# A change to a kernel

A Trainium2 kernel in raw Bass. Each change is traced through the code before it is run; then its result is given, and at the end why.

## The inputs

From the reference program:

~~~python
D_MODEL = 2048
BATCH = 1
SEQ = 256
DEPTH = 2
CHUNK = 64
Q_BLOCK = 128
N_MIXERS = 2
RMS_EPS = 1e-6
NEG_INF = -1e30
MLA_HEADS = 16
MLA_Q_RANK = 512
MLA_KV_RANK = 512
MLA_NOPE = 128
MLA_ROPE = 64
MLA_V = 128
MLA_QK = MLA_NOPE + MLA_ROPE
MLA_IN = MLA_Q_RANK + MLA_KV_RANK + MLA_ROPE
ROPE_THETA = 10000.0
FOX_HEADS = 16
FOX_HEAD_DIM = D_MODEL // FOX_HEADS
FOX_IN = 4 * D_MODEL + FOX_HEADS
PEER_HEADS = 8
PEER_N_KEYS = 128
PEER_N_EXPERTS = PEER_N_KEYS * PEER_N_KEYS
PEER_D_KEY = 256
PEER_D_HALF = PEER_D_KEY // 2
PEER_TOPK = 16
PEER_TOKEN_BLOCK = 128
kernel_name = 'hybrid_mla_fox_peer_streaming_encoder'
_drawn_inputs = setup_inputs
def setup_inputs(seed: int = 0) -> dict:
    key = jax.random.key(seed)
    ks = jax.random.split(key, 24)
    f32 = jnp.float32
    n_a = (DEPTH + N_MIXERS - 1) // N_MIXERS
    n_b = DEPTH // N_MIXERS
    def nrm(k, shape, scale):
        return jax.random.normal(k, shape, f32) * scale
    def gain(k, shape):
        return 1.0 + 0.02 * jax.random.normal(k, shape, f32)
    x = jax.random.normal(ks[0], (BATCH, SEQ, D_MODEL), f32)
    start = jax.random.randint(ks[1], (BATCH, 1), 0, 8 * SEQ, dtype=jnp.int32)
    positions = (start + jnp.arange(SEQ, dtype=jnp.int32)[None, :]).astype(jnp.int32)
    fox_b_f = jnp.linspace(1.0, 6.0, FOX_HEADS, dtype=f32)[None, :] + 0.1 * jax.random.normal(ks[15], (n_b, FOX_HEADS), f32)
    return {
        'x': x,
        'positions': positions,
        'norm_mix_g': gain(ks[2], (DEPTH, D_MODEL)),
        'norm_ffn_g': gain(ks[3], (DEPTH, D_MODEL)),
        'mla_w_in': nrm(ks[4], (n_a, D_MODEL, MLA_IN), D_MODEL ** -0.5),
        'mla_g_qa': gain(ks[5], (n_a, MLA_Q_RANK)),
        'mla_w_qb': nrm(ks[6], (n_a, MLA_Q_RANK, MLA_HEADS * MLA_QK), MLA_Q_RANK ** -0.5),
        'mla_g_kva': gain(ks[7], (n_a, MLA_KV_RANK)),
        'mla_w_kvb': nrm(ks[8], (n_a, MLA_KV_RANK, MLA_HEADS * (MLA_NOPE + MLA_V)), MLA_KV_RANK ** -0.5),
        'mla_g_q': gain(ks[9], (n_a, MLA_QK)),
        'mla_g_k': gain(ks[10], (n_a, MLA_QK)),
        'mla_w_o': nrm(ks[11], (n_a, MLA_HEADS * MLA_V, D_MODEL), (MLA_HEADS * MLA_V) ** -0.5),
        'fox_w_in': nrm(ks[12], (n_b, D_MODEL, FOX_IN), D_MODEL ** -0.5),
        'fox_b_f': fox_b_f,
        'fox_g_q': gain(ks[13], (n_b, FOX_HEAD_DIM)),
        'fox_g_k': gain(ks[14], (n_b, FOX_HEAD_DIM)),
        'fox_w_o': nrm(ks[16], (n_b, D_MODEL, D_MODEL), D_MODEL ** -0.5),
        'peer_w_q': nrm(ks[17], (DEPTH, D_MODEL, PEER_HEADS * PEER_D_KEY), D_MODEL ** -0.5),
        'peer_sub_keys': nrm(ks[18], (DEPTH, 2, PEER_N_KEYS, PEER_D_HALF), PEER_D_HALF ** -0.5),
        'peer_u': nrm(ks[19], (DEPTH, PEER_N_EXPERTS, D_MODEL), D_MODEL ** -0.5),
        'peer_v': nrm(ks[20], (DEPTH, PEER_N_EXPERTS, D_MODEL), PEER_HEADS ** -0.5),
    }
def setup_inputs(seed=0):
    import zlib
    import numpy as np
    out = dict(_drawn_inputs(seed))
    spreads = {}
    factors = {'mla_g_qa': 2.809, 'mla_g_q': 2.806, 'mla_g_k': 2.916, 'fox_g_q': 5.53, 'fox_g_k': 5.787}
    for name, (base, spread) in spreads.items():
        noise = np.random.default_rng([zlib.crc32(name.encode()), seed]).standard_normal(out[name].shape)
        drawn = base * np.exp(spread * noise) if base else spread * noise
        out[name] = jnp.asarray(drawn.astype(out[name].dtype))
    for name, factor in factors.items():
        out[name] = (out[name] * factor).astype(out[name].dtype)
    return out
~~~

## The kernel

This version passes the check below. Parts that the changes do not touch are left out, as marked.

~~~python
from contextlib import ExitStack
import numpy as np
import concourse.bass as bass
from concourse import mybir
ALU = mybir.AluOpType
ACT = mybir.ActivationFunctionType
AX_X = mybir.AxisListType.X
F32 = mybir.dt.float32
I32 = mybir.dt.int32
U32 = mybir.dt.uint32
F32R = mybir.dt.float32r
P = 128
NB = 2
T = NB * P
D = 2048
KC = D // P
TILE = 512
# ... lines 18 to 28 left out
PHEADS, KEYS, TOPK = 8, 128, 16
RING = 4
# ... lines 31 to 40 left out
PQ_TILES = 4
# ... lines 42 to 49 left out
WIDE = 2 * TILE
# ... lines 51 to 58 left out
OUT_BANKS = (3, 5)
# ... lines 60 to 65 left out
        self.sem, self.n = sem, n
# ... lines 67 to 76 left out
        self.eng, self.sem, self.base, self.n = eng, sem, 0, 0
# ... lines 78 to 88 left out
def rows_view(w):
    return w.rearrange("(k p) n -> p k n", p=P)
def hybrid_encoder(nc, x, positions, norm_mix_g, norm_ffn_g, mla_w_in, mla_g_qa, mla_w_qb, mla_g_kva,
                   mla_w_kvb, mla_g_q, mla_g_k, mla_w_o, fox_w_in, fox_b_f, fox_g_q, fox_g_k, fox_w_o,
                   peer_w_q, peer_sub_keys, peer_u, peer_v, inv_freq, out):
    with ExitStack() as ctx:
        def sb(name, shape, dt=F32):
            return ctx.enter_context(nc.sbuf_tensor(name, shape, dt))
# ... lines 97 to 101 left out
        def sem(name):
            return ctx.enter_context(nc.semaphore(name))
        resid = sb("resid", [P, NB, D])
        normed, normed_at = sb_and_place("normed", [P, NB, D])
        normedT, normedT_at = sb_and_place("normedT", [P, KC, T])
# ... lines 107 to 111 left out
        x_high = parts_over("x_high", normedT_at, [KC, T])
        other = parts_over("other", normed_at, [KC, T])
        attn_lows = parts_over("attn_lows", share_at, [KC, T])
        room, room_at = sb_and_place("room", [P, 2 * RING * D])
# ... lines 116 to 151 left out
        scores = share[:, 0:D]
        peer_qT = share[:, D:D + 2 * T].rearrange("p (c t) -> p c t", c=2)
        scores_ahead = share[:, D:2 * D]
        ident = sb("ident", [P, P])
        mask_mla = sb("mask_mla", [P, T])
        decayT = mask_mla
        mask_fox = sb("mask_fox", [P, T])
        upto = sb("upto", [P, T])
        iota = sb("iota", [P, TOPK])
        inv_row = sb("inv_row", [P, HALF])
        pos_i = sb("pos_i", [P, NB], I32)
        pos_f = sb("pos_f", [P, NB])
        trig = sb("trig", [P, 2 * NB * ROPE])
        cos2 = trig[:, 0:NB * ROPE].rearrange("p (b r) -> p b r", b=NB)
        sin2 = trig[:, NB * ROPE:2 * NB * ROPE].rearrange("p (b r) -> p b r", b=NB)
        w_forget = trig[:, :].rearrange("p (k n) -> p k n", k=KC)
        g_qa, g_kva = share[:, 0:Q_RANK], share[:, Q_RANK:Q_RANK + KV_RANK]
# ... lines 169 to 174 stand in the diff
        k_rot = sb("k_rot", [P, NB, ROPE])
        fl = k_rot[:, :, :].rearrange("p b r -> p (b r)")[:, 0:6 * HEADS].rearrange("p (m h) -> p m h", m=6)
        keysT = sb("keysT", [P, 4, KEYS])
        stat = sb("stat", [P, 96])
        n_sum, n_root, n_inv = stat[:, 0:2], stat[:, 2:4], stat[:, 4:6]
# ... lines 180 to 184 left out
        pick = sb("pick", [P, 2, KEYS])
        work = sb("work", [P, 2 * TOPK, TOPK])
        work_flat = work[:, :, :].rearrange("p a b -> p (a b)")
        pick_flat = pick[:, :, :].rearrange("p c n -> p (c n)")
# ... lines 189 to 191 left out
        top_s = sb("top_s", [P, 2, TOPK])
        top_i = sb("top_i", [P, 2, TOPK], U32)
        top_if = sb("top_if", [P, 2, TOPK])
        cand = sb("cand", [P, TOPK * TOPK])
        best = sb("best", [P, TOPK])
        best_pos = sb("best_pos", [P, TOPK], U32)
        pair = sb("pair", [P, 2, TOPK], U32)
        pair_f = sb("pair_f", [P, 2 * TOPK])
        key_f = sb("key_f", [P, 2 * TOPK])
        soft = sb("soft", [P, 4])
        soft_e = sb("soft_e", [P, TOPK])
        gates = sb("gates", [P, 2, TOPK])
        index = sb("index", [P, 2, TOPK], U32)
        dots = sb("dots", [P, RING])
# ... lines 206 to 211 stand in the diff
        def keep(n):
            kept_at[0] += n
            return kept[:, kept_at[0] - n:kept_at[0]]
        past_kT = keep(HEADS * P).rearrange("p (h t) -> p h t", h=HEADS)
        past_v = keep(D)
# ... lines 217 to 222 left out
        assert kept_at[0] <= KC * TILE
        b_scores = (scores_ahead, scores)
# ... lines 225 to 228 left out
        psum = ctx.enter_context(nc.psum_tensor("psum", [P, 8, TILE], F32))
        def gbank(half, b):
            return psum[:, 2 * half + b, :]
# ... lines 232 to 244 left out
        dve_steps, act_steps = sem("dve_steps"), sem("act_steps")
        w_full = [sem(f"w_full{i}") for i in range(2)]
        w_used = [sem(f"w_used{i}") for i in range(2)]
        g_full = [sem(f"g_full{i}") for i in range(2)]
# ... lines 249 to 254 stand in the diff
        unit_high, unit_low, unit_used = sem("unit_high"), sem("unit_low"), sem("unit_used")
        forget_loaded = sem("forget_loaded")
        stage_full = [sem(f"stage_full{r}") for r in range(STAGES)]
        stage_used = sem("stage_used")
# ... lines 259 to 267 left out
        pq_full = [sem(f"pq_full{r}") for r in range(PQ_TILES)]
        axpy_done, queried = sem("axpy_done"), sem("queried")
        ht_full, ht_done, ht_low = sem("ht_full"), sem("ht_done"), sem("ht_low")
# ... lines 271 to 277 left out
        o_added = sem("o_added")
        query_full, query_done, match_full, match_done = (
            sem(n) for n in ("query_full", "query_done", "match_full", "match_done"))
# ... lines 281 to 283 left out
        pick_ready, pick_used = sem("pick_ready"), sem("pick_used")
        best_ready, exp_ready, gate_ready, index_ready = (
            sem(n) for n in ("best_ready", "exp_ready", "gate_ready", "index_ready"))
        u_full = [sem(f"u_full{r}") for r in range(RING)]
        v_full = [sem(f"v_full{r}") for r in range(RING)]
# ... lines 289 to 291 left out
        class Attn:
            def __init__(self, layer, nh, tiles, w0, g0):
# ... lines 294 to 299 left out
                def ev(name, n):
                    return Events(sem(f"{name}{layer}"), n)
# ... lines 302 to 324 left out
        S_IN = 0
        S_O0 = S_IN + 2
# ... lines 327 to 330 left out
        S_O, G_O = (S_O0,), (G_O0,)
# ... lines 332 to 346 left out
        def psum_tile(n):
            m = n + (G_IN if n < S_O0 else G_O0 - S_O0)
            return m % 2, m // 2
# ... lines 350 to 363 left out
        def _(sp):
            def load_tile(half, number, parts):
                sp.wait_ge(w_used[half], number + 1)
                assert len(parts) == 4
                for dst, src in parts:
                    sp.dma_start(dst, src).then_inc(w_full[half], 16)
# ... lines 370 to 373 left out
            def load_gains(p, g):
                sp.dma_start(gain_row, g.broadcast_to([P, D])).then_inc(gains_loaded, 16)
            for b in range(NB):
                sp.dma_start(resid[:, b, :], x[0, b * P:(b + 1) * P, :]).then_inc(x_loaded[b], 16)
            load_gains(0, norm_mix_g[0:1, :])
            def load_quarters(n, i, w, cols, width=TILE, free=False):
                for q in range(4):
                    if not free:
                        if q < 3:
                            sp.wait_ge(unit_used, 3 * (n + 2 * i - 1) + q + 1)
                        else:
                            half, number = psum_tile_before(n, i)
                            sp.wait_ge(g_full[half], 2 * number + 2)
                    sp.dma_start(values(q, width), w[:, 4 * q:4 * q + 4, cols]).then_inc(unit_full[q], 16)
            def all_used(n):
                half, number = psum_tile(n)
                sp.wait_ge(g_full[half], 2 * number + 2)
            def halves_used(n):
                for half in range(2):
                    sp.wait_ge(w_used[half], n // 2 + 1)
            def small_operands():
                count = 0
                for dst, src in (
# ... lines 397 to 403 left out
                    (g_qrope[:, :], mla_g_q[0:1, NOPE:MLA_QK].broadcast_to([P, ROPE])),
                    (g_krope[:, :], mla_g_k[0:1, NOPE:MLA_QK].broadcast_to([P, ROPE])),
                    (g_qa[:, :], mla_g_qa.broadcast_to([P, Q_RANK])),
                    (g_kva[:, :], mla_g_kva.broadcast_to([P, KV_RANK])),
                    (b_f[:, :], fox_b_f.broadcast_to([P, HEADS])),
                    (keys_n[:, :, :], peer_sub_keys.rearrange("l c n d -> n (l c) d")),
                ):
                    sp.dma_start(dst, src).then_inc(small_loaded, 16)
                    count += 1
                assert count == N_SMALL
            w_in = rows_view(mla_w_in[0])
            sp.dma_start(rope_w, w_in[:, :, Q_RANK + KV_RANK:Q_RANK + KV_RANK + ROPE]).then_inc(rope_loaded, 16)
            for t in range(2):
# ... lines 417 to 422 stand in the diff
                for t, (w, n) in enumerate(((w_qb, 2 * MLA_QK), (w_kvb, 2 * (NOPE + VDIM)))):
                    half, number = mla.w(g, t)
                    load_tile(half, number, quarters(half, w, bass.ds(g * n, n), n))
            halves_used(W_PQ0)
            w = rows_view(mla_w_o[0])
            with sp.Fori(0, 2) as i:
                for t in range(2):
# ... lines 430 to 440 stand in the diff
                                 w[:, 4 * q:4 * q + 4, h * 2 * P:(h + 1) * 2 * P]).then_inc(pq_full[r], 16)
# ... lines 442 to 448 stand in the diff
                    sp.wait_ge(stage_used, n - STAGES + 1)
                return n % STAGES
            def stage_gain(job, m, g):
                r = staged(job, m)
                sp.dma_start(stage[:, r].rearrange("p c n -> p (c n)"),
                             g.broadcast_to([P, D])).then_inc(stage_full[r], 16)
            def stage_wide(job, m, w, e, c0):
                r = staged(job, m)
                sp.dma_start(wide(r), w[:, 2 * e:2 * e + 2, c0:c0 + WIDE]).then_inc(stage_full[r], 16)
            ow, qw = rows_view(fox_w_o[0]), rows_view(peer_w_q[1])
# ... lines 459 to 470 left out
            for b in range(NB):
                sp.wait_ge(peer_added, NB + b + 1)
                sp.dma_start(out[0, b * P:(b + 1) * P, :], resid[:, b, :]).then_inc(stored, 16)
            sp.wait_ge(stored, 16 * NB)
        @block.gpsimd
        def _(pool):
# ... lines 477 to 503 left out
            def low_parts_looped(n0, tiles):
                with pool.Fori(0, tiles) as i:
                    low_parts([n0 + i])
            u_table, v_table = (a.rearrange("l n d -> (l n) d") for a in (peer_u, peer_v))
            def gather_u(n):
                number, s, r = n // SLOTS, n % SLOTS, n % RING
                if s == 0:
                    pool.wait_ge(index_ready, number + 1)
                if n >= RING:
                    pool.wait_ge(dot_done, n - RING + 1)
                pool.indirect_dma_start(u_ring[:, r, :], None, u_table,
                                        bass.IndirectOffsetOnAxis(index[:, number % 2, s:s + 1], 0)
# ... lines 516 to 521 stand in the diff
                pool.indirect_dma_start(v_ring[:, r, :], None, v_table,
                                        bass.IndirectOffsetOnAxis(index[:, number % 2, s:s + 1], 0)
                                        ).then_inc(v_full[r], 16)
            pool.wait_ge(unit_high, 1)
# ... lines 526 to 530 left out
            low_parts_looped(S_O0, 4)
# ... lines 532 to 539 left out
        def _(pe):
            for s in (*w_used,):
                pe.sem_inc(s, 1)
            def transpose(dst, src, k=P):
                return pe.transpose(dst, src, ident[0:k, 0:k])
# ... lines 545 to 553 stand in the diff
                    last.then_inc(ht_full, 1)
            def norm_transposes(p):
                for b in range(NB):
                    block_transposes(p, b)
                pe.wait_ge(ht_low, 8 * (p // 2 + 1))
            def split_gemm(n, i, width, high, low, chunks_ready=None, steps=()):
                gh, gn = psum_tile_at(n, i)
                for q in range(4):
                    pe.wait_ge(unit_low, 4 * (n + 2 * i) + q + 1)
                    if chunks_ready is not None:
                        pe.wait_ge(attn_low, chunks_ready + q + 1)
                    for b in range(NB):
                        if q == 0:
                            pe.wait_ge(evac[gh], 2 * gn + b + 1)
                        for c in range(4):
                            k = 4 * q + c
                            rows = slice(b * P, (b + 1) * P)
                            dst = gbank(gh, b)[:, 0:width]
                            pe.matmul(dst, high[:, k, rows], w_high[:, k, 0:width], start=k == 0, stop=False)
                            pe.matmul(dst, high[:, k, rows], w_low[:, k, 0:width], start=False, stop=False)
                            last = pe.matmul(dst, low[:, k, rows], w_high[:, k, 0:width],
                                             start=False, stop=k == KC - 1)
                        if q == 3:
                            last.then_inc(g_full[gh], 1)
                        elif b == NB - 1:
                            last.then_inc(unit_used, 1)
                        if steps:
                            steps.pop(0)()
# ... lines 582 to 602 left out
            def latent():
# ... lines 604 to 611 left out
                split_gemm(S_IN + 1, 0, KV_RANK, x_high, other,
                           steps=[lambda: None] * 5 + [lambda: turned(0, 0), lambda: turned(0, 1)])
# ... lines 614 to 629 left out
            def attention(at, g):
# ... lines 631 to 657 left out
                def values(j):
# ... lines 659 to 661 left out
                    if j == 0:
                        for t in range(at.tiles - 2, at.tiles):
                            gh, gn = at.g(g, t)
                            pe.wait_ge(evac[gh], 2 * gn + 4)
# ... lines 666 to 683 left out
            def mla_products(g, t):
                (wh, wn), (gh, gn) = mla.w(g, t), mla.g(g, t)
                n = (2 * MLA_QK, 2 * (NOPE + VDIM))[t]
                def piece(b, ks):
                    if ks[0] == 0:
                        pe.wait_ge(w_full[wh], 64 * (wn + 1))
                        pe.wait_ge(evac[gh], 2 * gn + b + 1)
# ... lines 691 to 693 left out
                    if ks[-1] == RC - 1:
                        last.then_inc(g_full[gh], 1)
                return [lambda b=b, ks=ks: piece(b, ks)
                        for b in range(NB) for ks in (range(0, RC // 2), range(RC // 2, RC))]
            def release(g, t):
                (wh, wn), (gh, gn) = mla.w(g, t), mla.g(g, t)
                pe.wait_ge(g_full[gh], 2 * gn + 2)
                pe.sem_inc(w_used[wh], 1)
            def mla_groups():
# ... lines 703 to 711 left out
                with pe.Fori(0, mla.groups - 1) as g:
# ... lines 713 to 716 left out
                    steps, kv = attention(mla, g), mla_products(g + 1, 1)
                    for i, step in enumerate(steps):
# ... lines 719 to 721 left out
                        run(kv[i:i + 1])
                for kind in range(2):
                    qk_transposes(mla, mla.groups - 1, kind, [])
                release(mla.groups - 1, 1)
# ... lines 726 to 739 stand in the diff
                                     normedT[:, k, :], start=k == 0, stop=k == KC - 1)
                if s % 4 == 3:
                    last.then_inc(query_full, 1)
            def match(h):
                pe.wait_ge(query_full, 2 * h + 2)
                pe.sem_inc(queried, 1)
                pe.wait_ge(query_done, 2 * h + 2)
                pe.wait_ge(match_done, h)
                for b in range(NB):
                    for c in range(2):
                        last = pe.matmul(psum[:, 6 + b, c * KEYS:(c + 1) * KEYS], peer_qT[:, c, b * P:(b + 1) * P],
                                         keysT[:, c, :], start=True, stop=True)
# ... lines 752 to 761 stand in the diff
                    pe.wait_ge(first_copied, 2 * (b + 1))
                    for c in range(2):
# ... lines 764 to 773 stand in the diff
                pe.sem_inc(queried, 1)
                pe.sem_inc(query_full, 2)
                first_matches(1)
            def accumulate(n):
                r, at = n % RING, n % WINDOW
                if at == 0 and n:
                    pe.wait_ge(peer_added, n // WINDOW)
                if n == 0:
                    pe.wait_ge(ht_done, 16)
                pe.wait_ge(diag_ready, n + 1)
                pe.wait_ge(v_full[r], 16 * (n // RING + 1))
                for q in range(PE_BANKS):
                    mm = pe.matmul(psum[:, q, :], diag[:, r, :], v_ring[:, r, q * TILE:(q + 1) * TILE],
                                   start=at == 0, stop=at == WINDOW - 1, skip_group_check=True)
                mm.then_inc(mm_done, 1)
            def b_transposes(b, ffn, quads):
                pe.wait_ge(bn_done, 2 * b + ffn + 1)
                if not ffn and quads[0] == 0:
                    if b == 0:
                        pe.wait_ge(match_done, PHEADS)
# ... lines 794 to 969 left out
        def _(act):
            chain = Chain(act, act_steps)
            for s in evac:
                act.sem_inc(s, 2)
            def square_root(dst, src, width, ready):
                return nc.scalar.activation(dst, src, ACT.Sqrt, bias=EPS, scale=1.0 / width).then_inc(ready, 1)
            def norm(p):
                for b in range(NB):
# ... lines 978 to 984 stand in the diff
                                                    accum_out=n_sum[:, b:b + 1]))
                    chain.settle()
                    square_root(n_root[:, b:b + 1], n_sum[:, b:b + 1], D, norm_root)
                if p % 2:
                    return
                for b in range(NB):
                    if p == 0:
                        high_parts(S_IN, qs=(b,))
                    copy_transposed(p, b)
                    if p == 0 and b == 0:
                        act.wait_ge(rope_loaded, 16)
                        nc.scalar.activation(rope_high[:, :, :], rope_w, ACT.Copy).then_inc(rope_split, 1)
# ... lines 997 to 1004 stand in the diff
                for q in qs:
                    act.wait_ge(unit_full[q], 16 * (n + 1))
                    nc.scalar.activation(quarter(w_high, q, width), values(q, width), ACT.Copy).then_inc(unit_high, 1)
            def out_projection(at):
                at.ot_done.done(act, at.groups - 1, at.ot_done.n - 1)
                for c in range(4):
                    nc.scalar.activation(other[:, 4 * c:4 * c + 4, :], attnT[:, 4 * c:4 * c + 4, :],
                                         ACT.Copy).then_inc(attn_high, 1)
                for t in range(1, 4):
                    high_parts(S_O[at.layer] + t)
            def copy_out(gt, b, dst, n, func=ACT.Copy):
                gh, gn = gt
                act.wait_ge(g_full[gh], 2 * gn + b + 1)
                nc.scalar.activation(dst, gbank(gh, b)[:, 0:n], func).then_inc(evac[gh], 1)
            def latent():
# ... lines 1020 to 1025 left out
                def turned(t):
                    for b in range(NB):
                        act.wait_ge(lat_full, 2 * t + b + 1)
                        nc.scalar.activation((cqT, ckvT)[t][:, :, b * P:(b + 1) * P],
                                             sbank(b)[:, 0:RC * P].rearrange("p (c t) -> p c t", c=RC),
                                             ACT.Copy).then_inc(lat_done, 1)
# ... lines 1032 to 1059 left out
            def attention_steps(at, g, between=None):
# ... lines 1061 to 1069 left out
                def probs_copy(j):
# ... lines 1071 to 1073 left out
                    nc.scalar.activation(probsT[:, j % 2, 0:b + 1, :], pt_bank(j % 2)[:, 0:b + 1, :],
                                         ACT.Copy).then_inc(at.pt_done.sem, 1)
                def out_copy(j):
# ... lines 1077 to 1079 left out
                    nc.scalar.activation(attnT[:, bass.ds(at.nh * g + h, 1), b * P:(b + 1) * P], ot_bank(j % 2).unsqueeze(1),
                                         ACT.Copy).then_inc(at.ot_done.sem, 1)
# ... lines 1082 to 1120 left out
            def slot(n):
# ... lines 1122 to 1124 left out
                if n >= RING:
                    act.wait_ge(axpy_done, n - RING + 1)
# ... lines 1127 to 1130 left out
                chain.step(nc.scalar.activation(acts[:, 1, r:r + 1], acts[:, 0, r:r + 1], ACT.Copy,
                                                scale=gates[:, number % 2, s:s + 1]))
                if n >= RING:
                    act.wait_ge(mm_done, n - RING + 1)
                chain.settle()
                nc.scalar.activation(diag[:, r, :], ident[:, :], ACT.Copy,
                                     scale=acts[:, 1, r:r + 1]).then_inc(diag_ready, 1)
# ... lines 1138 to 1140 left out
                                     accum_out=soft[:, 1:2]).then_inc(exp_ready, 1)
            def copy_first_queries(b):
                for c in range(2):
                    act.wait_ge(first_query, 2 * b + c + 1)
# ... lines 1145 to 1160 stand in the diff
                act.wait_ge(match_full, h)
                nc.scalar.activation(peer_qT[:, c, :], psum[:, 4 + c, 0:T], ACT.Copy).then_inc(query_done, 1)
# ... lines 1163 to 1171 stand in the diff
                else:
                    act.wait_ge(peer_added, b + 1)
                chain.step(nc.scalar.activation(normed[:, b, :], resid[:, b, :], ACT.Square,
                                                accum_out=n_sum[:, b:b + 1]))
                chain.settle()
                square_root(n_root[:, b:b + 1], n_sum[:, b:b + 1], D, bn_root)
            def b_copies(b, ffn, quads):
                for q in quads:
                    act.wait_ge(bt_full, 8 * b + 4 * ffn + q + 1)
                    nc.scalar.activation(b_xT[:, 4 * q:4 * q + 4, :],
                                         psum[:, 3 + q, :].rearrange("p (k t) -> p k t", k=4),
                                         ACT.Copy).then_inc(bt_done, 1)
# ... lines 1184 to 1188 left out
            def in_copy(b, i):
# ... lines 1190 to 1192 left out
                if t < 2:
                    act.wait_ge(qk_full, 2 * (4 * b + 2 * g + t))
                    if b == 1:
                        act.wait_ge(index_ready, 2 * PHEADS)
                    nc.scalar.activation(b_raw[b], src, ACT.Copy).then_inc(in_evac, 1)
                elif t == 2:
# ... lines 1199 to 1202 left out
                    nc.scalar.activation(dst, src, ACT.Copy).then_inc(in_evac, 1)
# ... lines 1204 to 1209 left out
            def qk_copy(b, g, kind, half):
# ... lines 1211 to 1217 left out
                nc.scalar.activation(dst, psum[:, 6, :].rearrange("p (h t) -> p h t", h=4), ACT.Copy,
                                     scale=g_cols[:, 2 + kind:3 + kind]).then_inc(qk_copied, 1)
# ... lines 1220 to 1225 left out
            def probs_copy(b, h):
# ... lines 1227 to 1231 left out
                nc.scalar.activation(b_probsT[:, 0:b + 1, :],
                                     psum[:, 7, 0:(1 + b) * P].rearrange("p (k t) -> p k t", k=b + 1),
                                     ACT.Copy).then_inc(pt_done, 1)
            def out_copy(b, h):
                act.wait_ge(ot_full, HEADS * b + h + 1)
                nc.scalar.activation(b_attnT[:, h, :], psum[:, 7, T:T + P], ACT.Copy).then_inc(ot_done, 1)
            def pq_copy(b, half):
                act.wait_ge(stage_used, pq_summed(b, half))
                act.wait_ge(pqt_full, 4 * b + 2 * half)
                nc.scalar.activation(b_v, psum[:, 3:5, :].rearrange("p k n -> p (k n)"), ACT.Copy).then_inc(pq_evac, 1)
            def pq_turned(b, i):
# ... lines 1243 to 1245 left out
                nc.scalar.activation(b_qT[:, 0:4, :], psum[:, 5, :].rearrange("p (h t) -> p h t", h=4),
                                     ACT.Copy).then_inc(pqt_done, 1)
            def pq_scores(b, i):
                act.wait_ge(score_full, 4 * b + i + 1)
                nc.scalar.activation(b_scores[b][:, i * TILE:(i + 1) * TILE], psum[:, 6, :], ACT.Copy).then_inc(score_done, 1)
# ... lines 1251 to 1308 left out
            nc.scalar.activation(raw_v[0:ROPE, 0, T:2 * T], psum[0:ROPE, 6, 0:T], ACT.Copy).then_inc(rope_out, 1)
            act.wait_ge(keys_full, 1)
            nc.scalar.activation(keysT[:, :, :], psum[:, 7, :].rearrange("p (m n) -> p m n", m=4),
                                 ACT.Copy).then_inc(keys_done, 1)
            act.wait_ge(rope_turned, 1)
            nc.scalar.activation(raw_v[:, :, 0:ROPE], psum[:, 6, T:T + 2 * ROPE].rearrange("p (b r) -> p b r", b=NB),
                                 ACT.Copy).then_inc(rope_done, 1)
# ... lines 1316 to 1325 left out
        def _(dve):
# ... lines 1327 to 1332 left out
            def angles():
# ... lines 1334 to 1350 left out
                step(V.scalar_tensor_tensor(out=ang[:, 1], in0=ang[:, 0], scalar=-1.0, in1=ang[:, 0],
                                            op0=ALU.mult, op1=ALU.max))
                chain.settle()
                V.tensor_scalar(ang[:, 1], ang[:, 1], -1.0, TWO_PI / 4, ALU.mult, ALU.add).then_inc(angles_ready, 1)
                step(V.tensor_scalar(g_cols[:, 0:1], g_cols[:, 0:1], MLA_QK ** -0.5, None, ALU.mult))
                step(V.tensor_scalar(g_cols[:, 2:3], g_cols[:, 2:3], HD ** -0.5, None, ALU.mult))
                step(V.tensor_scalar(g_qrope[:, :], g_qrope[:, :], MLA_QK ** -0.5, None, ALU.mult))
                dve.wait_ge(trig_ready, 1)
                step(V.tensor_scalar(sin2[:, :, 0:HALF], ang[:, 2], -1.0, None, ALU.mult))
                step(V.tensor_copy(sin2[:, :, HALF:ROPE], ang[:, 2]))
                step(V.tensor_copy(cos2[:, :, 0:HALF], ang[:, 3]))
# ... lines 1362 to 1368 stand in the diff
                    dve.wait_ge(gains_loaded, 16 * (p + 1))
                    V.scalar_tensor_tensor(out=normed[:, b, :], in0=resid[:, b, :], scalar=n_inv[:, b:b + 1],
                                           in1=gain_row, op0=ALU.mult, op1=ALU.mult).then_inc(norm_done, 1)
                if p % 2 == 0:
                    dve.wait_ge(ht_full, 8 * (p + 1))
                    for b in range(NB):
                        for q in range(4):
                            dve.wait_ge(ht_done, 8 * p + 4 * b + q + 1)
                            chunks, rows = slice(4 * q, 4 * q + 4), slice(b * P, (b + 1) * P)
                            V.tensor_tensor(other[:, chunks, rows],
                                            psum[:, 4 * b + q, :].rearrange("p (k t) -> p k t", k=4),
                                            x_high[:, chunks, rows], ALU.subtract).then_inc(ht_low, 1)
            def sum_squares(src, junk, dst):
                return V.tensor_tensor_reduce(junk, src, src, 1.0, 0.0, ALU.mult, ALU.add, dst)
# ... lines 1383 to 1390 left out
            def latent():
# ... lines 1392 to 1401 left out
                for t, (raw, g) in enumerate(((raw_q, g_qa), (raw_k, g_kva))):
                    for b in range(NB):
                        dve.wait_ge(evac[(G_IN + t) % 2], 2 * ((G_IN + t) // 2) + b + 3)
# ... lines 1405 to 1409 left out
                    for b in range(NB):
                        V.scalar_tensor_tensor(out=(qn, kn)[t][:, b, :], in0=raw[:, b, :],
                                               scalar=l_inv[:, 2 * t + b:2 * t + b + 1], in1=g[:, :],
                                               op0=ALU.mult, op1=ALU.mult).then_inc(lat_norm, 1)
            def head_norms(at, g, kind, part=None):
# ... lines 1415 to 1418 left out
                gh, gn = at.g(g, kind)
                for b in range(NB if part != 1 else 0):
                    dve.wait_ge(evac[gh], 2 * gn + b + 3)
# ... lines 1422 to 1444 left out
                for b in range(NB):
                    def per_head(n):
                        return inv[:, b * nh:(b + 1) * nh].unsqueeze(2).broadcast_to([P, nh, n])
                    if at.fox:
                        V.tensor_tensor(dst[:, b, :].rearrange("p (h d) -> p h d", h=nh),
                                        raw[:, b, :].rearrange("p (h d) -> p h d", h=nh), per_head(P),
                                        ALU.mult).then_inc(at.qk_norm.sem, 1)
# ... lines 1452 to 1462 left out
                    else:
                        src = raw[:, b, :].rearrange("p (h d) -> p h d", h=nh)
                        step(V.tensor_tensor(nope, src[:, :, 0:NOPE], per_head(NOPE), ALU.mult))
                        V.tensor_tensor(rope, k_rot[:, b, :].unsqueeze(1).broadcast_to([P, nh, ROPE]),
                                        per_head(ROPE), ALU.mult).then_inc(at.qk_norm.sem, 1)
            def attention(at, g, between=None):
                nj = len(at.jobs)
                mask = mask_fox if at.fox else mask_mla
                def mask_and_max(j):
# ... lines 1472 to 1476 left out
                    V.tensor_tensor_reduce(masked[:, j % 2, 0:n], sbank(j % 2)[:, 0:n], mask[:, T - n:T], 1.0,
                                           LOWEST, ALU.add, ALU.max, row_max[:, j:j + 1]).then_inc(at.masked.sem, 1)
                    at.masked.done(dve, g, j)
                    V.tensor_scalar(neg_max[:, j:j + 1], row_max[:, j:j + 1], -1.0, None,
                                    ALU.mult).then_inc(at.negated.sem, 1)
                def finish(j):
# ... lines 1483 to 1488 left out
                    if at.fox:
                        if j == 0:
                            gh, gn = at.g(g, 3)
                            dve.wait_ge(evac[gh], 2 * gn + 4)
# ... lines 1493 to 1523 left out
            def add_projection(at):
                for c in range(4):
                    dve.wait_ge(attn_high, 4 * at.layer + c + 1)
# ... lines 1527 to 1543 stand in the diff
                if number < PHEADS:
                    src = pick
                else:
                    src = (scores, scores_ahead, scores)[number // PHEADS - 1][:, h * 2 * KEYS:(h + 1) * 2 * KEYS]
                    src = src.rearrange("p (c n) -> p c n", c=2)
                if part == 0:
                    if number < PHEADS:
                        dve.wait_ge(pick_ready, number + 1)
                    elif number < 2 * PHEADS:
                        dve.wait_ge(match_done, h + 1)
# ... lines 1554 to 1567 left out
                if part == 1:
# ... lines 1569 to 1583 left out
                    V.tensor_scalar(soft[:, 0:1], best[:, 0:1], -1.0, None, ALU.mult).then_inc(best_ready, 1)
                if part == 2:
# ... lines 1586 to 1603 left out
                    V.tensor_tensor(index[:, p, :], key_f[:, 0:TOPK], key_f[:, TOPK:2 * TOPK],
                                    ALU.add).then_inc(index_ready, 1)
# ... lines 1606 to 1608 left out
                    V.tensor_scalar(gates[:, p, :], soft_e[:, :], soft[:, 2:3], None, ALU.mult).then_inc(gate_ready, 1)
            def dot(n):
                r, b = n % RING, n // WINDOW % NB
                dve.wait_ge(u_full[r], 16 * (n // RING + 1))
                if n >= RING:
                    dve.wait_ge(diag_ready, n - RING + 1)
                V.tensor_tensor_reduce(u_ring[:, r, :], u_ring[:, r, :], normed[:, b, :], 1.0, 0.0,
                                       ALU.mult, ALU.add, dots[:, r:r + 1]).then_inc(dot_done, 1)
            def axpy(n):
                r, b = n % RING, n // WINDOW % NB
                dve.wait_ge(v_full[r], 16 * (n // RING + 1))
# ... lines 1620 to 1622 left out
                V.scalar_tensor_tensor(out=resid[:, b, PE_COLS:D], in0=v_ring[:, r, PE_COLS:D],
                                       scalar=acts[:, 1, r:r + 1], in1=resid[:, b, PE_COLS:D],
                                       op0=ALU.mult, op1=ALU.add).then_inc(axpy_done, 1)
            def close(window):
# ... lines 1627 to 1629 left out
                V.tensor_tensor(resid[:, b, 0:PE_COLS], psum[:, 0:PE_BANKS, :].rearrange("p q n -> p (q n)"),
                                resid[:, b, 0:PE_COLS], ALU.add).then_inc(peer_added, 1)
            def b_norm(b, ffn):
# ... lines 1633 to 1638 left out
                V.scalar_tensor_tensor(out=normed[:, b, :], in0=resid[:, b, :], scalar=n_inv[:, b:b + 1],
                                       in1=stage[:, r].rearrange("p c n -> p (c n)"),
                                       op0=ALU.mult, op1=ALU.mult).then_inc(bn_done, 1)
                dve.wait_ge(bn_done, 2 * b + ffn + 1)
                dve.sem_inc(stage_used, 1)
            def forget_sums(b):
# ... lines 1645 to 1648 left out
                V.scalar_tensor_tensor(out=fl[:, 1, :], in0=fl[:, 0, :], scalar=-1.0, in1=fl[:, 0, :],
                                       op0=ALU.mult, op1=ALU.max).then_inc(forget_in, 1)
# ... lines 1651 to 1654 left out
            def decays(b):
                dve.wait_ge(decay_full, b + 1)
                V.tensor_scalar(decayT[0:HEADS, b * P:(b + 1) * P], psum[0:HEADS, 7, 0:P], -1.0, None,
                                ALU.mult).then_inc(decay_ready, 1)
            def qk_squares(b, g, kind):
                dve.wait_ge(in_evac, 8 * b + 4 * g + kind + 1)
                for h in range(GHEADS):
                    cols = slice(h * P, (h + 1) * P)
# ... lines 1663 to 1667 left out
            def qk_norm(b, g, kind):
# ... lines 1669 to 1672 left out
                V.tensor_tensor(src, src, h_inv[:, 0:GHEADS].unsqueeze(2).broadcast_to([P, GHEADS, P]),
                                ALU.mult).then_inc(qk_normed, 1)
            def mask_and_max(b, h):
# ... lines 1676 to 1678 left out
                V.tensor_tensor_reduce(b_masked[:, 0:n], psum[:, 6, 0:n], mask_fox[:, T - n:T], 1.0,
                                       LOWEST, ALU.add, ALU.max, row_max[:, c:c + 1]).then_inc(s_masked, 1)
                dve.wait_ge(s_masked, number + 1)
                V.tensor_scalar(neg_max[:, c:c + 1], row_max[:, c:c + 1], -1.0, None, ALU.mult).then_inc(s_neg, 1)
            def gated(b, h):
# ... lines 1684 to 1689 left out
                V.scalar_tensor_tensor(out=b_og, in0=psum[:, 5, 0:P], scalar=inv_sum[:, c:c + 1],
                                       in1=b_gate[b][:, j * P:(j + 1) * P],
                                       op0=ALU.mult, op1=ALU.mult).then_inc(og_done, 1)
            def out_add(b, half):
                dve.wait_ge(stage_used, out_summed(b, half))
                cols = resid[:, b, half * WIDE:(half + 1) * WIDE]
                bank = OUT_BANKS[half]
                V.tensor_tensor(cols, psum[:, bank:bank + 2, :].rearrange("p k n -> p (k n)"), cols,
                                ALU.add).then_inc(out_added, 1)
# ... lines 1699 to 1751 left out
def kernel(**inputs):
# ... lines 1753 to 1756 left out
    def add(name, a):
# ... lines 1758 to 1767 left out
~~~

## The check

Each version is built for the chip and then run in the instruction-level simulator with its race detector on. The run must end, and the outputs must be finite and agree with the reference within bounds. A version can fail by a data race, a semaphore race, a deadlock, NaN or inf, wrong values, a read of memory that it has not written, or a refusal by the build. The simulator fills memory that was never written with NaN and refuses most reads of bytes that still belong to an earlier tile.

## Change 1, to the kernel above

~~~diff
--- before.py
+++ after.py
@@ -169,6 +169,7 @@
         keys_n = share[:, 1024:1024 + 4 * P].rearrange("p (m d) -> p m d", m=4)
         ang = share[:, 1536:1536 + 4 * T // 4].rearrange("p (m b f) -> p m b f", m=4, b=NB)
         g_cols = sb("g_cols", [P, 4])
+        ffn_cols = sb("ffn_cols", [P, KC])
         g_qrope = sb("g_qrope", [P, ROPE])
         g_krope = sb("g_krope", [P, ROPE])
         b_f = sb("b_f", [P, HEADS])
@@ -206,6 +207,7 @@
         acts = sb("acts", [P, 2, RING])
         diag = sb("diag", [P, RING, P])
         pq_tile = wbuf[:, :, :, :].rearrange("p h k n -> p (h k n)").rearrange("p (r k n) -> p r k n", r=PQ_TILES, k=KC)
+        pq_first = room[:, 3 * RING * D // 2:2 * RING * D].rearrange("p (k n) -> p k n", k=KC)
         stage = wbuf[:, 0].rearrange("p k n -> p (k n)").rearrange("p (s c n) -> p s c n", s=STAGES, c=4)
         kept = wbuf[:, 1].rearrange("p k n -> p (k n)")
         kept_at = [0]
@@ -249,6 +251,8 @@
         evac = [sem(f"evac{i}") for i in range(2)]
         norm_root, norm_done = sem("norm_root"), sem("norm_done")
         unit_full = [sem(f"unit_full{q}") for q in range(4)]
+        ffn_loaded, raw_turned, raw_done, first_loaded = (
+            sem(n) for n in ("ffn_loaded", "raw_turned", "raw_done", "first_loaded"))
         rope_loaded, rope_split, rope_split2, rope_full, rope_out, rope_turned, rope_done = (
             sem(n) for n in ("rope_loaded", "rope_split", "rope_split2", "rope_full", "rope_out", "rope_turned",
                              "rope_done"))
@@ -417,6 +421,8 @@
                 load_quarters(S_IN + t, 0, w_in, slice(t * Q_RANK, (t + 1) * Q_RANK), free=t == 0)
                 if t == 0:
                     small_operands()
+                    sp.dma_start(ffn_cols[:, :].unsqueeze(2), norm_ffn_g[0:1, :].rearrange("o (k p) -> p k o", p=P),
+                                 allow_slow_non_contiguous=True).then_inc(ffn_loaded, 16)
             all_used(S_IN + 1)
             w_qb, w_kvb = rows_view(mla_w_qb[0]), rows_view(mla_w_kvb[0])
             with sp.Fori(0, mla.groups) as g:
@@ -430,11 +436,12 @@
                     load_quarters(S_O0 + t, i, w, bass.ds(i * 2 * TILE + t * TILE, TILE))
             mla.ot_done.done(sp, mla.groups - 1, mla.ot_done.n - 1)
             load_gains(1, norm_ffn_g[0:1, :])
+            sp.dma_start(pq_first, rows_view(peer_w_q[0])[:, :, 0:2 * P]).then_inc(first_loaded, 16)
             all_used(S_O0 + 3)
             w = rows_view(peer_w_q[0])
-            for h in range(PHEADS):
-                r = h % PQ_TILES
-                if h >= PQ_TILES:
+            for h in range(1, PHEADS):
+                r = (h - 1) % PQ_TILES
+                if h > PQ_TILES:
                     sp.wait_ge(queried, h - PQ_TILES + 1)
                 for q in range(4):
                     sp.dma_start(pq_tile[:, r, 4 * q:4 * q + 4, :],
@@ -442,7 +449,7 @@
             fw = rows_view(fox_w_in[0])
             sp.wait_ge(o_added, 1)
             sp.dma_start(w_forget, fw[:, :, 4 * D:4 * D + HEADS]).then_inc(forget_loaded, 16)
-            sp.wait_ge(queried, PHEADS - 2)
+            sp.wait_ge(queried, PHEADS - 1)
             def staged(job, m):
                 n = LOADS * job + m
                 if n >= STAGES:
@@ -516,6 +523,8 @@
                                         ).then_inc(u_full[r], 16)
             def gather_v(n):
                 number, s, r = n // SLOTS, n % SLOTS, n % RING
+                if n == RING // 2:
+                    pool.wait_ge(queried, 1)
                 if n >= RING:
                     pool.wait_ge(mm_done, n - RING + 1)
                     pool.wait_ge(axpy_done, n - RING + 1)
@@ -545,9 +554,7 @@
             def block_transposes(p, b):
                 pe.wait_ge(norm_done, 2 * p + b + 1)
                 for q in range(4):
-                    if b and p % 2:
-                        pe.wait_ge(ht_done, 8 * p + q + 1)
-                    bank = q if p % 2 else 4 * b + q
+                    bank = 4 * b + q
                     for c in range(4):
                         k = 4 * q + c
                         last = transpose(psum[:, bank, c * P:(c + 1) * P], normed[:, b, k * P:(k + 1) * P])
@@ -726,14 +733,22 @@
                 run(attention(mla, mla.groups - 1))
             def out_projection(at):
                 s0 = S_O[at.layer]
-                for t in range(2):
-                    split_gemm(s0 + t, 0, TILE, other, attn_lows, None if t else 4 * at.layer)
-                for t in range(2):
-                    split_gemm(s0 + 2 + t, 0, TILE, other, attn_lows)
+                for t in range(4):
+                    steps = [lambda: None] * 3 + [lambda b=b: raw_transposes(t - 1, b) for b in range(NB)] if t else []
+                    split_gemm(s0 + t, 0, TILE, other, attn_lows, None if t else 4 * at.layer, steps)
+            def raw_transposes(t, b):
+                half, number = psum_tile(S_O0 + t)
+                pe.wait_ge(evac[half], 2 * number + b + 3)
+                if t >= 2:
+                    pe.wait_ge(raw_done, 2 * t + b - 3)
+                for c in range(4):
+                    k = 4 * t + c
+                    last = transpose(psum[:, 4 + (2 * t + b) % 4, c * P:(c + 1) * P], resid[:, b, k * P:(k + 1) * P])
+                last.then_inc(raw_turned, 1)
             def queries(h, s):
-                c, r = s // 4, h % PQ_TILES
+                c, r = s // 4, (h - 1) % PQ_TILES
                 if s % 4 == 0:
-                    pe.wait_ge(pq_full[r], 64 * (h // PQ_TILES + 1))
+                    pe.wait_ge(pq_full[r], 64 * ((h - 1) // PQ_TILES + 1))
                     pe.wait_ge(query_done, 2 * (h - 1) + c + 1)
                 for k in range(s % 4 * 4, s % 4 * 4 + 4):
                     last = pe.matmul(psum[:, 4 + c, 0:T], pq_tile[:, r, k, c * P:(c + 1) * P],
@@ -752,10 +767,10 @@
                 last.then_inc(match_full, 1)
             def first_head():
                 def first_queries(b):
-                    pe.wait_ge(ht_done, 8 + 4 * (b + 1))
+                    pe.wait_ge(raw_done, 2 * 3 + b + 1)
                     for c in range(2):
                         for k in range(KC):
-                            last = pe.matmul(psum[:, 4 + c, b * P:(b + 1) * P], pq_tile[:, 0, k, c * P:(c + 1) * P],
+                            last = pe.matmul(psum[:, 4 + c, b * P:(b + 1) * P], pq_first[:, k, c * P:(c + 1) * P],
                                              normedT[:, k, b * P:(b + 1) * P], start=k == 0, stop=k == KC - 1)
                         last.then_inc(first_query, 1)
                 def first_matches(b):
@@ -764,10 +779,10 @@
                         last = pe.matmul(psum[:, 6 + b, c * KEYS:(c + 1) * KEYS], peer_qT[:, c, b * P:(b + 1) * P],
                                          keysT[:, c, :], start=True, stop=True)
                     last.then_inc(match_full if b else first_match, 1)
-                block_transposes(1, 0)
-                pe.wait_ge(pq_full[0], 64)
+                raw_transposes(3, 0)
+                pe.wait_ge(first_loaded, 16)
                 first_queries(0)
-                block_transposes(1, 1)
+                raw_transposes(3, 1)
                 first_matches(0)
                 first_queries(1)
                 pe.wait_ge(first_query, 4)
@@ -978,7 +993,9 @@
                     if p == 0:
                         act.wait_ge(x_loaded[b], 16)
                     elif p % 2:
-                        act.wait_ge(o_added, p // 2 + 1)
+                        for t in range(2, 4):
+                            half, number = psum_tile(S_O0 + t)
+                            act.wait_ge(evac[half], 2 * number + b + 3)
                     else:
                         act.wait_ge(peer_added, NB)
                     chain.step(nc.scalar.activation(squares[:, b, :], resid[:, b, :], ACT.Square,
@@ -997,8 +1014,8 @@
             def copy_transposed(p, b):
                 for q in range(4):
                     act.wait_ge(ht_full, 8 * p + 4 * b + q + 1)
-                    bank = q if p % 2 else 4 * b + q
-                    dst = (normedT if p % 2 else x_high)[:, 4 * q:4 * q + 4, b * P:(b + 1) * P]
+                    bank = 4 * b + q
+                    dst = x_high[:, 4 * q:4 * q + 4, b * P:(b + 1) * P]
                     nc.scalar.activation(dst, psum[:, bank, :].rearrange("p (k t) -> p k t", k=4),
                                          ACT.Copy).then_inc(ht_done, 1)
             def high_parts(n, width=TILE, qs=range(4)):
@@ -1145,16 +1162,17 @@
                     nc.scalar.activation(peer_qT[:, c, b * P:(b + 1) * P], psum[:, 4 + c, b * P:(b + 1) * P],
                                          ACT.Copy).then_inc(first_copied, 1)
             def first_head():
-                copy_transposed(1, 0)
                 copy_first_queries(0)
-                copy_transposed(1, 1)
                 act.wait_ge(first_match, 1)
-                nc.scalar.activation(pick_flat, psum[:, 6, 0:2 * KEYS], ACT.Copy).then_inc(pick_ready, 1)
+                act.wait_ge(norm_done, 2 + NB)
+                nc.scalar.activation(pick_flat, psum[:, 6, 0:2 * KEYS], ACT.Copy,
+                                     scale=n_inv[:, 0:1]).then_inc(pick_ready, 1)
                 copy_first_queries(1)
                 act.wait_ge(first_copied, 4)
                 act.sem_inc(query_done, 2)
                 act.wait_ge(match_full, 1)
-                nc.scalar.activation(scores[:, 0:2 * KEYS], psum[:, 7, 0:2 * KEYS], ACT.Copy).then_inc(match_done, 1)
+                nc.scalar.activation(scores[:, 0:2 * KEYS], psum[:, 7, 0:2 * KEYS], ACT.Copy,
+                                     scale=n_inv[:, 1:2]).then_inc(match_done, 1)
                 soften(0)
             def copy_queries(h, c):
                 act.wait_ge(query_full, 2 * h + c + 1)
@@ -1163,9 +1181,10 @@
             def copy_matches(h):
                 act.wait_ge(match_full, h + 1)
                 act.wait_ge(pick_used, h)
-                nc.scalar.activation(pick_flat, psum[:, 6, 0:2 * KEYS], ACT.Copy).then_inc(pick_ready, 1)
+                nc.scalar.activation(pick_flat, psum[:, 6, 0:2 * KEYS], ACT.Copy,
+                                     scale=n_inv[:, 0:1]).then_inc(pick_ready, 1)
                 nc.scalar.activation(scores[:, h * 2 * KEYS:(h + 1) * 2 * KEYS], psum[:, 7, 0:2 * KEYS],
-                                     ACT.Copy).then_inc(match_done, 1)
+                                     ACT.Copy, scale=n_inv[:, 1:2]).then_inc(match_done, 1)
             def b_square(b, ffn):
                 if ffn:
                     act.wait_ge(out_added, 2 * (b + 1))
@@ -1362,7 +1381,11 @@
                 step(V.tensor_copy(cos2[:, :, HALF:ROPE], ang[:, 3]))
                 chain.settle()
             def norm(p):
+                if p:
+                    keep_turned(3, 0)
                 for b in range(NB):
+                    if p and b:
+                        keep_turned(3, 1)
                     dve.wait_ge(norm_root, 2 * p + b + 1)
                     step(V.reciprocal(n_inv[:, b:b + 1], n_root[:, b:b + 1]))
                     chain.settle()
@@ -1527,17 +1550,25 @@
                     chunks = slice(4 * c, 4 * c + 4)
                     V.tensor_tensor(attn_lows[:, chunks, :], attnT[:, chunks, :],
                                     other[:, chunks, :], ALU.subtract).then_inc(attn_low, 1)
-                g0 = G_O[at.layer]
-                with dve.Fori(0, 2) as i:
-                    for t in range(2):
-                        gh, gn = (g0 + t) % 2, (g0 + t) // 2 + i
-                        for b in range(NB):
-                            dve.wait_ge(g_full[gh], 2 * gn + b + 1)
-                            cols = resid[:, b, bass.ds(i * 2 * TILE + t * TILE, TILE)]
-                            V.tensor_tensor(cols, gbank(gh, b), cols, ALU.add).then_inc(evac[gh], 1)
-                for t in range(2):
-                    dve.wait_ge(evac[(g0 + t) % 2], 2 * ((g0 + t) // 2 + 1) + 4)
+                dve.wait_ge(ffn_loaded, 16)
+                for t in range(4):
+                    half, number = psum_tile(S_O0 + t)
+                    for b in range(NB):
+                        dve.wait_ge(g_full[half], 2 * number + b + 1)
+                        cols = resid[:, b, t * TILE:(t + 1) * TILE]
+                        V.tensor_tensor(cols, gbank(half, b), cols, ALU.add).then_inc(evac[half], 1)
+                    for b in range(NB if t < 3 else 0):
+                        keep_turned(t, b)
+                for t in range(2, 4):
+                    half, number = psum_tile(S_O0 + t)
+                    dve.wait_ge(evac[half], 2 * number + 4)
                 dve.sem_inc(o_added, 1)
+            def keep_turned(t, b):
+                chunks = slice(4 * t, 4 * t + 4)
+                dve.wait_ge(raw_turned, 2 * t + b + 1)
+                V.tensor_tensor(normedT[:, chunks, b * P:(b + 1) * P],
+                                psum[:, 4 + (2 * t + b) % 4, :].rearrange("p (k t) -> p k t", k=4),
+                                ffn_cols[:, chunks].unsqueeze(2).broadcast_to([P, 4, P]), ALU.mult).then_inc(raw_done, 1)
             def choose(number, part):
                 layer, b, p = number // (NB * PHEADS), number // PHEADS % NB, number % 2
                 h = number % PHEADS
~~~

### Trace

1. Hunks, in order.
- `ffn_cols` [P, 16] is new in SBUF.
- `pq_first` is a view of `room[12288:16384]`.
- Four semaphores are new: `ffn_loaded`, `raw_turned`, `raw_done`, `first_loaded`.
- SP loads `ffn_cols` after the small operands.
- SP loads `pq_first` after `mla.ot_done`; the query tiles then run h = 1..7 in slot (h-1)%4, and the stage wait becomes `queried` ≥ 7.
- Pool's `gather_v(2)` waits `queried` ≥ 1.
- PE `block_transposes` loses its odd-p branch.
- PE `out_projection` is unrolled; `raw_transposes` uses banks 4..7.
- PE `queries` and `first_head` use the new slots and waits.
- ACT `norm(1)` waits on `evac`, not on `o_added`.
- ACT `copy_transposed` loses its odd-p branch, and `first_head` no longer calls it.
- ACT match copies scale by `n_inv`.
- DVE `norm(1)` and `add_projection` call the new `keep_turned`, which writes `normedT`.

2. `ffn_cols` first: 16 floats, 64 bytes per partition, so space hardly moves. The view "o (k p) -> p k o" is [128, 16, 1], matching `unsqueeze(2)`. DVE waits `ffn_loaded` ≥ 16 before `keep_turned` reads it. The writer precedes the reader.

3. `pq_first` has 16384 - 12288 = 4096 floats = 16 × 256, which is the source's shape. The reader waits `first_loaded` ≥ 16. Which attention buffers lie in that quarter of `room` is in lines left out, as is the home of `attnT` and of `squares`. No finding can rest on that.

4. Query slots: h = 1..4 fill slots 0..3. h = 5 refills slot 0 after `queried` ≥ 2. Is that head 1's release? `first_head` adds one for head 0 and `match(h)` adds one for head h, so 2 means head 1 is done. h = 7 waits for 4, meaning head 3, the last user of slot 2. PE waits `pq_full[r]` ≥ 64·((h-1)//4+1): h = 1 needs 64 and h = 5 needs 128. Both totals match four DMAs of 16 per tile.

5. `stage` is `wbuf[:, 0]`, slots 0 and 1, last used by heads 5 and 6. Their release is `queried` = 7 = `PHEADS - 1`. The constant moved by the right amount.

6. V slots 2 and 3, if `v_ring` is the upper half of `room`, would overlie `pq_first`. Pool waits `queried` ≥ 1 at n = 2, and n = 3 follows on the same queue. PE raises that semaphore after `pe.wait_ge(first_query, 4)`, which is met at completion of the matmuls reading `pq_first`.

7. The lambdas: `raw_transposes(t - 1, b)` captures t late. Does a later t leak in? The list has five entries, and one `split_gemm` pops up to eight, one per (q, b), all inside the same loop trip. For t = 1 the fourth and fifth pops turn tile 0. The capture is harmless.

8. `raw_transposes` banks: t = 0 gives 4, 5; t = 1 gives 6, 7; t = 2 gives 4, 5 again after `raw_done` ≥ 1 and 2; t = 3 gives 6, 7 after 3 and 4. `keep_turned` increments in the order (0,0), (0,1), (1,0), and so on, so value 2(t-2)+b+1 is the reader of the same bank. Matmul outputs of the projection stay in `gbank` 0..3. The Trainium skill's PSUM page makes collisions a matter of bank and quadrant; these banks are distinct.

9. The wait `evac[half], 2 * number + b + 3`: ACT seeds 2, and each tile adds 2, so tile number's b = 0 addition to `resid` brings 2·number + 3. PE therefore reads `resid` after the addition. DVE's `keep_turned(0, b)` waits for `raw_turned` from PE's tile 1; the evacuations that `raw_transposes(0, b)` waits for, DVE has already issued. No cycle appears there.

10. `normedT` overlies `x_high`. The projection reads `other` and `attn_lows`, and DVE has finished its own `attnT` subtraction before `keep_turned(0, 0)`. Even if `attnT` shared those bytes, that order would hold: `keep_turned(0, 0)` waits for `raw_turned`, which PE adds after it has waited `attn_low` ≥ 4.

11. `first_head` on PE: `raw_transposes(3, 0)` writes bank 6, then `first_queries(0)` waits `raw_done` ≥ 7, all four quarters of b = 0. That count also frees banks 4 and 5 (values 5 and 6) and bank 6 (value 7). `raw_transposes(3, 1)` writes bank 7, `first_queries(1)` waits 8, and `first_matches(1)` may then write bank 7. The copies of banks 4 and 5 are covered by `first_copied` ≥ 2.

12. ACT scales: `norm_done` ≥ 2 + NB = 4 comes after both `n_inv` columns of `norm(1)`. DVE gets there by `norm_root` 3 and 4, `gains_loaded` 32, and `raw_turned` 7 and 8, none needing ACT's match copies. Scaling the scores by the row's inverse root mean square is the same algebra as scaling the row, and the column gain is already in `normedT`. `b_norm(0)` rewrites `n_inv[:, 0]` only after DVE has waited for the picks.

13. ACT `norm(1)` starts on b = 0 before tile 3's b = 1 is finished. It reads `resid[:, 0, :]` after the tile 2 and tile 3 evacuations of b = 0; earlier tiles precede those on DVE. Only the hidden home of `squares` is open.

14. Removed increments now. `copy_transposed` was called by ACT for p = 0 (b = 0, 1) and p = 1 (b = 0, 1), four `.then_inc(ht_done, 1)` each: 8 + 8 = 16. The old `first_head` wait `8 + 4 * (b + 1)`, at most 16, agrees. The change deletes both `copy_transposed(1, ...)` calls. `norm(1)` returns at `if p % 2`, before its own call. So `ht_done` stops at 8. Who still waits for more?

15. PE `accumulate`, untouched by the diff, has:
`if n == 0:` / `pe.wait_ge(ht_done, 16)`.
It is the first PE accumulation of layer 0's experts. Could another source lift the count from 8 to 16? `keep_turned` increments `raw_done`, `raw_transposes` increments `raw_turned`, and `block_transposes` increments `ht_full`. Every printed increment of `ht_done` is in `copy_transposed`. A p = 2 call would come after `act.wait_ge(peer_added, NB)`, which itself needs this accumulation. Increments hidden before this point would have put the old count above 16 and weakened the old b waits.

16. What follows the block: `mm_done` never rises. `gather_v(4)` waits `mm_done` ≥ 1, ACT's `slot(4)` waits `mm_done` ≥ 1, and DVE's window closing needs the PE sums. `peer_added` stays at 0 and SP never stores. PE's queue stands at the wait.

17. The other consumers of the removed counts are clean: DVE's `ht_full` and `ht_done` waits in `norm` are only for even p, at most 8 each, ACT's `ht_full` wait in `copy_transposed` is now only for p = 0, at most 8, and PE's `ht_low` wait is 8 for p = 0.

18. Weighing: the new banks, slots and scale ordering hold in the printed lines; the unseen placement of `room` leaves only a possible race. The stale `ht_done` ≥ 16 against a maximum of 8 is certain on every schedule. The run is forecast to stop in layer 0's expert accumulation, a hang.

Verdict before the run: it deadlocks (chance of passing: 3 in 100).

### Result

The version deadlocked.

~~~text
DeadlockException: Deadlock detected!
simulate(): machine quiescent with 5 timeline(s) still parked — deadlock:
  The program has branches, so an instruction said to be still to come may never run.
  Core 0: PE is stuck at I-6478 (EventSemaphore, just before kernel.py:801): ht_done (Sem177) is 8 and must be >= 16. Everything found on this core that adds to it has run; ACT I-11344 (Activation, kernel.py:1019) is the last in program order.
  Core 0: PL is stuck at I-761 (EventSemaphore, just before kernel.py:531): mm_done (Sem221) is 0 and must be >= 1. PE I-6481 (Matmult, kernel.py:801) would add 1, but comes 3 instructions after I-6478, where PE is stuck; 511 more instructions would add to it.
  Core 0: SP is stuck at I-253 (DMACopy, kernel.py:447): queried (Sem175) is 1 and must be >= 2. PE I-6559 (EventSemaphore, just before kernel.py:765) would add 1, but comes 70 instructions after I-6478, where PE is stuck; 6 more instructions would add to it.
  Core 0: ACT is stuck at I-11679 (EventSemaphore, just before kernel.py:1153): mm_done (Sem221) is 0 and must be >= 1. PE I-6481 (Matmult, kernel.py:801) would add 1, but comes 3 instructions after I-6478, where PE is stuck; 511 more instructions would add to it.
  Core 0: DVE is stuck at I-16900 (EventSemaphore, just before kernel.py:1654): v_full0 (Sem215) is 16 and must be >= 32. PL I-764 (DMACopy, kernel.py:531) would add 16, but comes 2 instructions after I-761, where PL is stuck; 126 more instructions would add to it.
~~~

## Trying a fix

Steps 14 and 15 found this fault: PE I-6478 is `pe.wait_ge(ht_done, 16)` in `accumulate`, and `ht_done` ends at 8. Banks 0 to 3 now need the projection's evacuations instead; `raw_done` ≥ 8 follows all of them on DVE.

~~~diff
--- before.py
+++ after.py
@@ -795,5 +795,5 @@
                     pe.wait_ge(peer_added, n // WINDOW)
                 if n == 0:
-                    pe.wait_ge(ht_done, 16)
+                    pe.wait_ge(raw_done, 8)
                 pe.wait_ge(diag_ready, n + 1)
                 pe.wait_ge(v_full[r], 16 * (n // RING + 1))
~~~

`keep_turned` adds to `raw_done` once per tile and block, 4 × 2 = 8, and `first_queries(1)` already needs that 8, so the new wait adds no dependency and no cycle. No space is added. The other parked engines wait behind PE. What remains is what the stop hid: later slot reuse in `pq_tile`, `stage` and `kept`, the life of `n_inv`, and the final values. The printed orders favour a pass. Chance of passing: 84 in 100.

The patched version passed the check.

The pass confirms that the count was the fault, that nothing else in the check stood behind it, and that the doubts over unseen places in `room` did not trouble it; the patched version was not run on a chip. The patch cures the hang and gives up nothing: `first_queries(1)` already waits for the same 8. `gbank` puts the projection in banks 0 to 3; how many of them `accumulate` writes rests on `PE_BANKS`, which is left out. Since PE has already met the same wait in `first_queries(1)`, deleting the stale wait should do as well; that was not run.

## Why change 1 failed

The rule that decides the case comes from the code and the message: a wait above the sum of all increments is never met. The Trainium skill's hang page lists unsatisfiable semaphore waits as a cause, so a chip would hang too (not run). Before the change, the wait for 16 was met once ACT had copied layer 0's odd-p transposes out of banks 0 to 3.

The trace in hindsight. Steps 14 and 15 decided it and hold, and step 16 followed the stall to Pool and ACT. One clause of step 1 is false: PE's `out_projection` already ran in plain Python loops, so nothing was unrolled there; it is DVE's `add_projection` that lost a `Fori`. The forecast does not rest on it. Step 3 and the open point on `squares` in step 13 rested on left-out lines; step 6 on a supposed place of `v_ring`; step 12's remark on `b_norm(0)` on partly unprinted lines. The message shows that PE got through `first_head` and ACT and DVE into the expert loop, which bears out the absence of an earlier cycle in steps 9 and 12.

To carry over. When a change deletes calls that increment a semaphore, recount its total and compare it with every remaining wait on it, those outside the diff included; here one stale threshold in `accumulate` stopped all five engines.
